# A change to a kernel

A Trainium2 kernel in Tile. Each change is traced through the code before it is run; then its result is given, and at the end why.

## The inputs

From the reference program:

~~~python
D_MODEL = 1024
BATCH = 1
SEQ = 512
DEPTH = 1
D_MIX = 2 * D_MODEL
D_CONV = D_MIX // 2
D_LRU = D_MIX - D_CONV
CONV_GROUPS = 8
LRU_HEADS = 8
LRU_HEAD_DIM = D_LRU // LRU_HEADS
CONV_KERNEL = 31
SHORT_CONV = 4
LRU_C = 8.0
D_IN = 3 * D_CONV + 2 * D_LRU
EPS = 1e-6
N_META = 16
GRID_W = 64
Q_BLOCK = 128
ROPE_THETA = 10000.0
MLA_HEADS = 4
Q_LORA = 256
KV_LORA = 128
NOPE_DIM = 128
ROPE_DIM = 64
V_DIM = 128
QK_DIM = NOPE_DIM + ROPE_DIM
GQA_HEADS = 4
GQA_KV_HEADS = 2
GQA_DIM = 128
AXIAL_HALF = GQA_DIM // 2
MLA_WIDTH = MLA_HEADS * V_DIM
GQA_WIDTH = GQA_HEADS * GQA_DIM
MIX_WIDTH = MLA_WIDTH + GQA_WIDTH
IN_SPLITS = (Q_LORA, KV_LORA, ROPE_DIM, GQA_HEADS * GQA_DIM, GQA_KV_HEADS * GQA_DIM, GQA_KV_HEADS * GQA_DIM)
IN_COLS = sum(IN_SPLITS)
IN_OFFSETS = tuple(int(o) for o in np.cumsum(IN_SPLITS)[:-1])
N_EXPERTS = 32
TOP_K = 4
D_FF = D_MODEL
SWIGLU_LIMIT = 7.0
SWIGLU_ALPHA = 1.702
RMS_EPS = 1e-6
LN_EPS = 1e-5
DEEPNORM_ALPHA = (2.0 * DEPTH) ** 0.25
def setup_inputs(seed=0):
    out = dict(first_inputs(seed))
    for name, value in second_inputs(seed + 1).items():
        if name != "x":
            out[name + "_2"] = value
    return out
def setup_inputs(seed=0):
    import zlib
    import numpy as np
    out = dict(_drawn_inputs(seed))
    spreads = {}
    factors = {'dw_b': 4.444,
     'cln_b': 6.888,
     'pw2_b': 3.803,
     'br': 8.0,
     'bi': 4.67,
     'g_q_a_2': 4.67,
     'g_q_gqa_2': 5.606,
     'g_k_gqa_2': 5.089,
     'b_router_2': 3.538,
     'b_gate_up_2': 8.0,
     'b_down_2': 6.41,
     'ln2_b_2': 2.853}
    for name, (base, spread) in spreads.items():
        noise = np.random.default_rng([zlib.crc32(name.encode()), seed]).standard_normal(out[name].shape)
        drawn = base * np.exp(spread * noise) if base else spread * noise
        out[name] = __import__('jax').numpy.asarray(drawn.astype(out[name].dtype))
    for name, factor in factors.items():
        out[name] = (out[name] * factor).astype(out[name].dtype)
    return out
~~~

## The kernel

This version passes the check below. Parts that the changes do not touch are left out, as marked.

~~~python
from contextlib import ExitStack
import numpy as np
import concourse.bass as bass
import concourse.tile as tile
from concourse import mybir
from concourse._compat import with_exitstack
F32 = mybir.dt.float32
F32R = mybir.dt.float32r
BF16 = mybir.dt.bfloat16
I32 = mybir.dt.int32
AF = mybir.ActivationFunctionType
OP = mybir.AluOpType
PSUM = bass.MemoryType.PSUM
DRAM = bass.MemoryType.DRAM
D = 1024
S = 512
NM = 16
NK = S + NM
HK = NK // 2
# ... lines 20 to 29 left out
def _tables():
# ... lines 31 to 42 left out
    cc, sc = block(col)
    rope = np.stack([np.concatenate([cm, cm]), np.concatenate([sm, sm]),
# ... lines 45 to 47 left out
    sq = np.zeros((128, 5, 128), f)
    sq[:, 0] = np.eye(128, dtype=f)
    sq[p, 1, swap] = 1.0
# ... lines 51 to 57 left out
class Weights:
    def __init__(self, nc, pools, slots):
        self.nc, self.slots = nc, list(slots)
        self.parts = [(pools, f"wpart{i}") for i in range(2)]
        self.todo, self.raw, self.part = [], [], []
    def add(self, *loads, split=True, n=2048):
        self.todo.append((loads, split, n))
    def issue(self):
        if not self.todo:
            return
        loads, split, n = self.todo.pop(0)
        pool, tag = slot = self.slots.pop(0)
        t = pool.tile([128, 2048], F32, tag=tag, name="wraw", bufs=1)
        for view, src in loads:
# ... lines 72 to 76 left out
    def split(self):
        t, s, n, slot = self.raw.pop(0)
        if not s:
            self.part.append((t, slot))
            return
        self.slots.append(slot)
        pool, tag = slot = self.parts.pop(0)
        self.parts.append(slot)
        hi = pool.tile([128, 2048], F32R, tag=tag + "h", name="whi", bufs=1)
        lo = pool.tile([128, 2048], F32R, tag=tag + "l", name="wlo", bufs=1)
        self.nc.scalar.copy(out=hi[:, :n], in_=t[:, :n])
        self.nc.vector.tensor_tensor(out=lo[:, :n], in0=t[:, :n], in1=hi[:, :n].bitcast(F32), op=OP.subtract)
        self.part.append((hi, lo))
        self.issue()
# ... lines 91 to 93 left out
    def ahead(self, n):
        while len(self.part) < n and self.raw:
            self.split()
    def get(self, ahead=1):
        self.ahead(1 + ahead)
        return self.part.pop(0)
@with_exitstack
def block_kernel(ctx, tc, A, out, dbg=None, upto=99):
# ... lines 102 to 104 left out
    def dump(name, ap):
        if name in dbg:
            sp.dma_start(out=dbg[name], in_=ap)
    const = ctx.enter_context(tc.tile_pool(name="const", bufs=1))
    ps = ctx.enter_context(tc.tile_pool(name="ps", bufs=1, space=PSUM))
    dram = ctx.enter_context(tc.tile_pool(name="dram", bufs=1, space=DRAM))
    wp = ctx.enter_context(tc.tile_pool(name="wp", bufs=3))
    msch = ctx.enter_context(ExitStack())
    msch.enter_context(tc.manual_schedule())
    def psa(name="pa", shape=(128, 512)):
        return ps.tile(list(shape), F32, tag="a", name=name, bufs=4)
    def pss(name="pss"):
        return ps.tile([128, 2, 512], F32, tag="s", name=name, bufs=2)
    def mm3(o, l, r, first, last):
        (lh, ll), (rh, rl) = l, r
        pe.matmul(o, lh, rh, start=first, stop=False)
        pe.matmul(o, lh, rl, start=False, stop=False)
        pe.matmul(o, ll, rh, start=False, stop=last)
    def split(pl, src, shape, tag, bufs=None, hi_engine=None):
        hi = pl.tile(shape, F32R, tag=tag + "h", name=tag + "h", bufs=bufs)
        lo = pl.tile(shape, F32R, tag=tag + "l", name=tag + "l", bufs=bufs)
        split_to(hi, lo, src)
        return hi, lo
    def split_to(hi, lo, src):
        act.copy(out=hi, in_=src)
        dve.tensor_tensor(out=lo, in0=src, in1=hi.bitcast(F32), op=OP.subtract)
    def bcast(v, pl, tag, bufs=None):
        t = pl.tile([128, D], F32, tag=tag, name=tag, bufs=bufs)
        pool.dma_start(out=t, in_=bass.AP(tensor=v.tensor, offset=v.offset, ap=[[0, 128], [1, D]]))
        return t
    RAW, RAWX = 2, 6
    W = Weights(nc, wp, [(wp, f"wraw{i}") for i in range(RAW)])
# ... lines 137 to 140 left out
    def kn(k, n):
        return lambda t: t[:, :k * n].rearrange("p (k n) -> p k n", k=k)
    mod_w, w_in, w_out = A["mod_w"][0], A["w_in"][0], A["w_out"][0]
    def add_cols(w, c0, n=256):
        W.add((kn(8, n), w[:, c0:c0 + n].rearrange("(k p) n -> p k n", p=128)), n=8 * n)
    for c in range(8):
        W.add(*[(lambda t, q_=q_: k8(t)[:, :, 128 * q_:128 * q_ + 128],
                 w_in[:, 1024 * q_ + 128 * c:1024 * q_ + 128 * c + 128].rearrange("(k p) n -> p k n", p=128))
                for q_ in range(2)])
    def add_gates(i):
        W.add(*[(lambda t, q_=q_: t[:, 256 * q_:256 * q_ + 256].rearrange("p (h e) -> p h e", h=2),
                 A[w][0, 2 * i:2 * i + 2].rearrange("h p e -> p h e")) for q_, w in enumerate(("wr", "wi"))], split=False)
    for i in range(4):
        add_cols(w_in, 3072 + 256 * i)
        add_cols(w_in, 2048 + 256 * i)
        add_gates(i)
    for i in range(4):
        add_cols(w_in, 4096 + 256 * i)
        W.add((kn(2, 1024), mod_w[256 * i:256 * i + 256, 2048:3072].rearrange("(k p) n -> p k n", p=128)), split=False)
    for i in range(4):
        add_cols(A["pw2_w"][0], 256 * i)
    for i in range(8):
        W.add((kn(2, 1024), w_out[256 * i:256 * i + 256, :].rearrange("(k p) n -> p k n", p=128)))
# ... lines 164 to 189 stand in the diff
    def passes(n):
        p = [(n, *u) for u in G + DN[:2]] if n < NI else []
        return p[:2] + ([(n - 1, *u) for u in DN[2:]] if n else []) + p[2:]
    def add_pass(n, of):
        for e, g, q_ in passes(n):
            gu, dn = of(e)
            w = dn if g == 2 else gu[:, 1024 * g:1024 * g + 1024]
            W.add((kn(2, 1024), w[256 * q_:256 * q_ + 256, :].rearrange("(k p) n -> p k n", p=128)))
    for n in range(NE):
        add_pass(n, lambda e: (w_gu[e], w_dn[e]))
    stA, pX, st = ExitStack(), ExitStack(), ExitStack()
    pB = st.enter_context(tc.tile_pool(name="pB", bufs=1))
    px = pX.enter_context(tc.tile_pool(name="px", bufs=1))
    R = px.tile([128, 4, 128], F32, name="R")
    pool.memset(R, 0.0)
    x_in = A["x"][0]
    xt = [px.tile([128, D], F32, name=f"x{i}") for i in range(4)]
    for i in range(4):
        sp.dma_start(out=xt[i], in_=x_in[128 * i:128 * i + 128, :])
    mod_u = []
    for k in range(8):
        t = px.tile([128, 2048], F32, tag="mraw", name="mraw", bufs=6)
        sp.dma_start(out=t, in_=mod_w[128 * k:128 * k + 128, 0:2048])
        mod_u.append(t)
    Rc = px.tile([8, 128], F32, name="Rc")
    act.dma_start(out=Rc, in_=A["c"][0].rearrange("(r p) -> r p", p=128))
    sq5 = const.tile([128, 5, 128], F32, name="sq5")
    act.dma_start(out=sq5, in_=A["t_sq"])
    ident = sq5[:, 0, :]
    def row_load(i, r0, src):
        pool.dma_start(out=R[r0:r0 + src.shape[0], i, :], in_=src)
    for r0, name in ((0, "norm_g"), (8, "mod_b"), (32, "dw_b"), (40, "cln_g"), (48, "cln_b"), (56, "pw2_b"),
                     (64, "sc_b"), (72, "br"), (80, "bi"), (88, "lam")):
        row_load(0, r0, A[name][0].rearrange("(r p) -> r p", p=128))
    row_load(0, 96, A["sc_w"][0].rearrange("j (r p) -> (j r) p", p=128))
    dw = A["dw_w"][0].rearrange("j (r p) -> (j r) p", p=128)
    row_load(1, 0, dw[0:128])
    row_load(2, 0, dw[128:248])
    row_load(3, 8, A["g_q_a_2"][0].rearrange("(r p) -> r p", p=128))
    for r0, name in ((10, "g_kv_a_2"), (11, "g_q_gqa_2"), (12, "g_k_gqa_2")):
        row_load(3, r0, A[name])
    for r0, name in ((13, "g_o_mla_2"), (17, "g_o_gqa_2")):
        row_load(3, r0, A[name][0].rearrange("(r p) -> r p", p=128))
    W.prefetch()
    eps = const.tile([128, 2], F32, name="eps")
    dve.memset(eps[:, 0:1], EPS)
    dve.memset(eps[:, 1:2], LN_EPS)
    ones = const.tile([128, 128], F32, name="ones")
    dve.memset(ones, 1.0)
    inv1k = const.tile([128, 128], F32, name="inv1k")
    dve.memset(inv1k, 1.0 / D)
    nT = px.tile([128, 8, S], F32, name="nT")
    ss = const.tile([128, 64], F32, name="ss")
    for i in range(4):
        junk = px.tile([128, D], F32, tag="junk", name="junk", bufs=2)
        act.activation(out=junk, in_=xt[i], func=AF.Square, accum_out=ss[:, i:i + 1])
    act.activation(out=ss[:, 4:8], in_=ss[:, 0:4], func=AF.Sqrt, scale=1.0 / D, bias=eps[:, 0:1])
    dve.reciprocal(out=ss[:, 8:12], in_=ss[:, 4:8])
    C = const.tile([128, 4, 128], F32, name="C")
    def columns(i):
        pt = psa("ptr")
        pe.transpose(pt[:, 0:128], R[:, i, :], ident)
        act.copy(out=C[:, i, :], in_=pt[:, 0:128])
    def col(c0, n=1, t=0):
# ... lines 254 to 256 left out
    g_q_a, g_kv_a, g_q_g, g_k_g = col(8, 2, 3), col(10, 1, 3), col(11, 1, 3), col(12, 1, 3)
    g_o = col(13, 8, 3)
# ... lines 259 to 277 left out
    for k in range(8):
        pt = psa("ptx")
        for i in range(4):
            pe.transpose(pt[:, 128 * i:128 * i + 128], xt[i][:, 128 * k:128 * k + 128], ident)
        act.copy(out=nT[:, k, :], in_=pt)
# ... lines 283 to 293 left out
    hh = pB.tile([128, 8, S], F32R, tag="hh", name="hh")
    hl = pB.tile([128, 8, S], F32R, tag="hl", name="hl")
# ... lines 296 to 307 left out
    pA = stA.enter_context(tc.tile_pool(name="pA", bufs=1))
# ... lines 309 to 313 left out
    dve.reciprocal(out=po, in_=po)
# ... lines 315 to 329 left out
    def proj(o, w, m, xs, nk, n):
        (wh, wl) = w
        wv = [t[:, :nk * n].rearrange("p (k n) -> p k n", k=nk) for t in (wh, wl)]
# ... lines 333 to 338 left out
    VV = 13
# ... lines 340 to 342 left out
    def conv31(c):
        v, st_ = vt[c], {}
        def start():
            st_["o"] = acc[:, c, :] if c in POOL_CONV else pss("pc")[:, 0, :]
            act.activation(out=st_["o"], in_=v[:, 30:30 + S], func=AF.Identity, scale=dw_col(30, c),
                           bias=dw_b[:, c:c + 1])
# ... lines 349 to 398 left out
        t, slot = W.get(0)
# ... lines 400 to 415 left out
    t2 = {}
# ... lines 417 to 434 left out
        wg, slot = W.get(0)
# ... lines 436 to 443 left out
    def silu_proj(dst, i, mid=None, beside=None):
        w = W.get(1)
        for m in range(2):
# ... lines 447 to 449 left out
            p_ = psa("pcs")
# ... lines 451 to 457 left out
        silu_proj(scs, i, beside=gate_weights)
# ... lines 459 to 461 left out
    silu_proj(ylru, 0, beside=lambda: gate_acc(0))
    lru_b(range(4))
    silu_proj(ylru, 1, beside=lambda: gate_acc(1))
# ... lines 465 to 484 left out
    dve.tensor_reduce(out=cst[:, 0, :], in_=pst_[:, 0:32].rearrange("p (i c) -> p i c", c=8),
                      axis=mybir.AxisListType.X, op=OP.add)
    act.activation(out=cst[:, 1, :], in_=cst[:, 0, :], func=AF.Sqrt, bias=eps[:, 0:1])
    dve.reciprocal(out=cst[:, 1, :], in_=cst[:, 1, :])
# ... lines 489 to 504 left out
    ch = pB.tile([128, 8, S], F32R, tag="hh", name="ch")
    cl = pB.tile([128, 8, S], F32R, tag="hl", name="cl")
# ... lines 507 to 514 left out
    def yparts(u):
        ys = []
        for n in (2 * u, 2 * u + 1):
            src = yc[:, n, :] if n < 8 else ylru[:, n - 8, :]
            ys.append([pA.tile([128, S + 32], F32R, tag="vv", name="yb", bufs=VV)[:, 0:S] for _ in range(2)])
            split_to(*ys[-1], src)
        return ys
    for i in range(4):
        w = W.get(1)
        pps = [psa("pp"), psa("pp")]
        wv = [t.rearrange("p (k n) -> p k n", k=8) for t in w]
# ... lines 526 to 551 left out
    x2 = pB.tile([128, 4, D], F32, tag="hl", name="x2")
    pool.dma_start(out=x2, in_=x_in.rearrange("(i p) d -> p i d", p=128))
    def ln_stats(pl, src, n, dst, e):
        bs = pl.tile([128, 2, 6], F32, tag="bs", name="bs", bufs=2)
        for q_ in range(2):
            dve.bn_stats(out=bs[:n, q_, :], in_=src[:, 512 * q_:512 * q_ + 512])
        mv = pl.tile([128, 2], F32, tag="mv", name="mv", bufs=2)
        dve.bn_aggr(out=mv[:n], in_=bs[:n])
        act.activation(out=dst[:, 0:1], in_=mv[:n, 1:2], func=AF.Sqrt, bias=eps[:n, e:e + 1])
        dve.reciprocal(out=dst[:, 0:1], in_=dst[:, 0:1])
        dve.scalar_tensor_tensor(out=dst[:, 1:2], in0=mv[:n, 0:1], scalar=-1.0, in1=dst[:, 0:1],
# ... lines 563 to 566 left out
    hm = pB.tile([NM, D], F32, tag="hm", name="hm")
    pool.dma_start(out=hm, in_=A["meta_tokens_2"])
    acc8 = [psa("po0"), psa("po1"), psa("po2"), psa("po3")]
    s2 = [pss("po4"), pss("po5")]
    po = [s2[0], s2[1], acc8[0:2], acc8[2:4]]
    def po_(i, hf):
        return po[i][:, hf, :] if i < 2 else po[i][hf]
    def out_mm(u, w, ys, i):
        for kk in range(2):
            for hf in range(2):
                mm3(po_(i, hf), [t[:, 128 * i:128 * i + 128] for t in ys[kk]],
                    [t[:, 1024 * kk + 512 * hf:1024 * kk + 512 * hf + 512] for t in w], u == 0 and kk == 0,
                    u == 7 and kk == 1)
    for u in range(6):
        w = W.get(1)
# ... lines 582 to 585 left out
        if u == 2:
            ln_stats(pO, hm, NM, ss[0:NM, 16:18], 1)
            dve.tensor_scalar(out=hm, in0=hm, scalar1=ss[0:NM, 16:17], scalar2=ss[0:NM, 17:18], op0=OP.mult, op1=OP.add)
            affine(hm, NM, leg, leb)
    w6, w7 = W.get(1), W.get(0)
    y7 = yparts(7)
    h = pB.tile([128, 4, D], F32, tag="hh", name="h")
    h_d = dram.tile([S, D], F32, name="h_d")
    def emb(i):
        hi_ = h[:, i, :]
        for hf in range(2):
            sl_ = slice(512 * hf, 512 * hf + 512)
            dve.tensor_tensor(out=h[:, i, sl_], in0=po_(i, hf), in1=gb[:, sl_], op=OP.mult)
        dve.tensor_tensor(out=hi_, in0=hi_, in1=x2[:, i, :], op=OP.add)
        junk = pA.tile([128, D], F32, tag="lx", name="junk2")
        act.activation(out=junk, in_=hi_, func=AF.Square, accum_out=ss[:, 20 + i:21 + i])
        act.activation(out=ss[:, 24 + i:25 + i], in_=ss[:, 20 + i:21 + i], func=AF.Sqrt, scale=1.0 / D, bias=eps[:, 0:1])
        dve.reciprocal(out=ss[:, 28 + i:29 + i], in_=ss[:, 24 + i:25 + i])
        dve.scalar_tensor_tensor(out=hi_, in0=hi_, scalar=ss[:, 28 + i:29 + i], in1=fin, op0=OP.mult, op1=OP.mult)
        dump(f"x1_{i}", hi_)
        st_ = ss[:, 32 + 2 * i:34 + 2 * i]
        ln_stats(pO, hi_, 128, st_, 1)
        act.activation(out=hi_, in_=hi_, func=AF.Identity, scale=st_[:, 0:1], bias=st_[:, 1:2])
        affine(hi_, 128, leg, leb)
        pool.dma_start(out=h_d[128 * i:128 * i + 128, :], in_=hi_)
        dump(f"h_{i}", hi_)
    for i in range(4):
        out_mm(6, w6, ys, i)
# ... lines 614 to 630 stand in the diff
        for k in range(8):
            pe.transpose(pt[:, k // 4, 128 * (k % 4):128 * (k % 4) + 128], h[:, i, 128 * k:128 * k + 128], ident)
        src = pt.rearrange("p a (k n) -> p (a k) n", k=4)
        split_to(hT[0][:, :, 128 * i:128 * i + 128], hT[1][:, :, 128 * i:128 * i + 128], src)
    pt = psa("pthm")
    for k in range(8):
# ... lines 637 to 644 stand in the diff
        return p[:, :, 0:HK]
    def w2(t):
        return t.rearrange("p (a n) -> p a n", a=2)
    def zproj(w, n, cols, meta):
        wv = [t[:, :8 * n].rearrange("p (k n) -> p k n", k=8) for t in w]
        if meta:
            o = pss("pz")
            for q_ in range(2):
                for k in range(8):
                    mm3(o[:, q_, 0:HK], [cols(t[:, k, :]) for t in wv],
                        [t[:, k, HK * q_:HK * q_ + HK] for t in hT], k == 0, k == 7)
            return wide(o)
        o = psa("pz")
        for k in range(8):
            mm3(o, [cols(t[:, k, :]) for t in wv], [t[:, k, 0:S] for t in hT], k == 0, k == 7)
        return o
    def cslice(c0):
# ... lines 662 to 671 stand in the diff
            o = psa("psw")
            pe.matmul(o, permr, parts[0], start=True, stop=False)
            pe.matmul(o, permr, parts[1], start=False, stop=True)
            return o
        o = pss("psw")
        for q_ in range(2):
            sl_ = slice(HK * q_, HK * q_ + HK)
            pe.matmul(o[:, q_, 0:HK], permr, parts[0][:, sl_], start=True, stop=False)
            pe.matmul(o[:, q_, 0:HK], permr, parts[1][:, sl_], start=False, stop=True)
        return wide(o)
    def shp(ap, n):
# ... lines 683 to 695 stand in the diff
            while f0 < 128 * i + m:
# ... lines 697 to 884 stand in the diff
    acc_d = dram.tile([S, D], F32, name="acc_d")
    pK = ctx.enter_context(tc.tile_pool(name="pK", bufs=1, side="right"))
    stC = ExitStack()
    pC = stC.enter_context(tc.tile_pool(name="pC", bufs=1))
    l1g = bcast(A["ln1_g_2"], pC, "l1g")
    l1b = bcast(A["ln1_b_2"], pC, "l1b")
    rw = pC.tile([128, 8, NE], F32, tag="rw", name="rw")
    pool.dma_start(out=rw, in_=A["w_router_2"][0].rearrange("(k p) e -> p k e", p=128))
# ... lines 893 to 907 stand in the diff
        act.copy(out=bh, in_=bt)
# ... lines 909 to 916 stand in the diff
    selr = pK.tile([64, NE], F32R, name="selr")
    act.copy(out=selr, in_=sq5[0:64, 4, 33:65])
    aux = pK.tile([128, 4, 2, NE], F32, name="aux")
    for i in range(4):
        dve.tensor_scalar(out=aux[:, i, 0, :], in0=sq5[:, 4, 0:1].to_broadcast([128, NE]), scalar1=128.0 * i - S,
                          scalar2=None, op0=OP.add)
    NT = 40
    lg = pC.tile([128, 4, NT], F32, name="lg")
    dve.memset(lg[:, :, NE:], -3.0e38)
    pl_ = [None]
    def norm1(i):
        hi_ = hr[:, i, :]
        st_ = ss[:, 40 + 2 * i:42 + 2 * i]
        ln_stats(pC, hi_, 128, st_, 1)
        act.activation(out=hi_, in_=hi_, func=AF.Identity, scale=st_[:, 0:1], bias=st_[:, 1:2])
        affine(hi_, 128, l1g, l1b)
        pool.dma_start(out=h1_d[128 * i:128 * i + 128, :], in_=hi_)
    def logits(i):
        hi_ = hr[:, i, :]
        pt = pss("pth1")
        for k in range(8):
            pe.transpose(pt[:, k // 4, 128 * (k % 4):128 * (k % 4) + 128], hi_[:, 128 * k:128 * k + 128], ident)
        hT1 = pC.tile([128, 8, 128], F32, tag="hT1", name="hT1", bufs=2)
        act.copy(out=hT1, in_=pt.rearrange("p a (k n) -> p (a k) n", k=4))
        pl_ = psa("plog")
        for k in range(8):
            pe.matmul(pl_[:, 0:NE], hT1[:, k, :], rw[:, k, :], start=(k == 0), stop=(k == 7))
        dve.tensor_tensor(out=lg[:, i, 0:NE], in0=pl_[:, 0:NE], in1=rb, op=OP.add)
        h2 = pB.tile([128, D], F32, tag="hm", name="h2")
        act.activation(out=h2, in_=hi_, func=AF.Copy, scale=ALPHA)
        pool.dma_start(out=acc_d[128 * i:128 * i + 128, :], in_=h2)
    for hf in range(2):
        sl_ = slice(512 * hf, 512 * hf + 512)
        wa = [t.rearrange("p (k n) -> p k n", k=4) for t in W.get(1)]
        wb = [t.rearrange("p (k n) -> p k n", k=4) for t in W.get(1)]
        for i in range(4):
# ... lines 953 to 959 stand in the diff
            dve.scalar_tensor_tensor(out=hr[:, i, sl_], in0=hr[:, i, sl_], scalar=ALPHA, in1=t1, op0=OP.mult, op1=OP.add)
            if hf:
# ... lines 962 to 967 stand in the diff
    sel, gate, ex = rt[:, 0], rt[:, 1], rt[:, 2]
    for i in range(4):
        dve.max(out=m8[:, i, :], in_=lg[:, i, 0:NE])
    nmx = pC.tile([128, 4], F32, name="nmx")
    dve.tensor_scalar(out=nmx, in0=m8[:, :, 0], scalar1=-1.0, scalar2=None, op0=OP.mult)
    dve.memset(m8[:, :, 4:8], -3.0e38)
    lrep = pC.tile([128, 4, NT], F32, name="lrep")
    for i in range(4):
        dve.match_replace(out=lrep[:, i, :], in_to_replace=m8[:, i, :], in_values=lg[:, i, :], imm_value=-3.1e38)
    dve.tensor_tensor(out=sel, in0=lrep[:, :, 0:NE], in1=lg[:, :, 0:NE], op=OP.not_equal)
    selb = pC.tile([128, 4, NE], BF16, name="selb")
    dve.tensor_copy(out=selb, in_=sel)
    pp_ = psa("ppos")
    for i in range(4):
        for j in range(i + 1):
            pe.matmul(pp_[:, NE * i:NE * i + NE], trib[:, 0 if j == i else 1], selb[:, j, :], start=(j == 0), stop=(j == i))
    for j in range(4):
        pe.matmul(pp_[:, 4 * NE:5 * NE], trib[:, 1], selb[:, j, :], start=(j == 0), stop=(j == 3))
    for i in range(4):
        act.activation(out=ex[:, i, :], in_=lg[:, i, 0:NE], func=AF.Exp, bias=nmx[:, i:i + 1])
    dve.tensor_tensor(out=gate, in0=ex, in1=sel, op=OP.mult)
    gs = pC.tile([128, 4], F32, name="gs")
    dve.tensor_reduce(out=gs, in_=gate, axis=mybir.AxisListType.X, op=OP.add)
    dve.reciprocal(out=gs, in_=gs)
    dve.tensor_tensor(out=aux[:, :, 1, :], in0=gate, in1=gs.unsqueeze(2).to_broadcast([128, 4, NE]), op=OP.mult)
    posb = pK.tile([128, 4, NE], F32, name="posb")
# ... lines 994 to 996 left out
    xg2 = [pK.tile([128, D], F32, name=f"xg{i}") for i in range(2)]
# ... lines 998 to 1000 left out
    def onehot(place):
        oh = pK.tile([128, 4, 128], F32, tag="oh", name="oh", bufs=2)
        dve.tensor_tensor(out=oh, in0=iotab.unsqueeze(1).to_broadcast([128, 4, 128]),
                          in1=place.to_broadcast([128, 4, 128]), op=OP.is_equal)
        return oh
    def rows_at(oh, cols):
        pi_ = psa("pidx")
# ... lines 1008 to 1010 left out
    def rows_of(pi_):
        ix = pK.tile([128, 1], I32, tag="ix", name="ix", bufs=4)
        gt = pK.tile([128, 1], F32, tag="gt", name="gt", bufs=4)
# ... lines 1014 to 1017 left out
        pool.indirect_dma_start(out=xg, out_offset=None, in_=h1_d[:, :],
                                in_offset=bass.IndirectOffsetOnAxis(ap=ix, axis=0),
# ... lines 1020 to 1069 left out
    pM = stM.enter_context(tc.tile_pool(name="pM2", bufs=1))
    SIG7 = float(1.0 / (1.0 + np.exp(-1.702 * 7.0)))
    def pick(onehot_e, kt):
        t = pM.tile([128, 8, NE], F32, tag="pk", name="pk")
# ... lines 1074 to 1082 left out
    def transposed(xg, a):
        pt = psa("pxt")
# ... lines 1085 to 1099 left out
    def act_T(ac, c):
        pt = psa("pat")
# ... lines 1102 to 1141 left out
        for pt in it["pt"]:
# ... lines 1143 to 1147 left out
            it["at"] = [pM.tile([128, 8, 128], F32R, tag=t, name=t) for t in ("ath", "atl")]
# ... lines 1149 to 1159 left out
    def more(n):
        e = [sp.value_load(xt_i[0:1, k:k + 1], min_val=0, max_val=NE - 1) for k in range(NXS)]
        def of(i):
# ... lines 1163 to 1167 left out
    before = {0: [], 1: [(at_parts, -1, 2), (at_parts, -1, 3)], 2: [(place, 2)], 4: [(finish, -1), (gather, 2)],
              5: [(xparts, 1)], 6: [(glu, 0, 0)], 9: [(at_parts, 0, 0), (at_parts, 0, 1)], 10: [(glu, 0, 1)]}
# ... lines 1170 to 1180 left out
    for n in range(NI + 1):
# ... lines 1182 to 1192 left out
        for p, (e, g, q_) in zip(where, passes(n)):
# ... lines 1194 to 1196 left out
            if q_ == 0:
                bias = bgu[:, 1024 * g:1024 * g + 1024] if g < 2 else bdn
# ... lines 1199 to 1202 left out
            acc, src = it["acc"][g], it["xp"] if g < 2 else it["at"]
# ... lines 1204 to 1215 left out
    with tc.For_i(NXS, total, 1) as it:
        with tc.manual_schedule():
# ... lines 1218 to 1240 left out
            for g, (w, bias, src) in enumerate(((gu[:, 0:D], bguf[:, 0:D], xT), (gu[:, D:], bguf[:, D:], xT),
                                                (dn, bdnf, aT))):
                p_ = pss("pg")
# ... lines 1244 to 1298 left out
~~~

## The check

Each version is built for the chip and then run in the instruction-level simulator with its race detector on. The run must end, and the outputs must be finite and agree with the reference within bounds. A version can fail by a data race, a semaphore race, a deadlock, NaN or inf, wrong values, a read of memory that it has not written, or a refusal by the build. The simulator fills memory that was never written with NaN and refuses most reads of bytes that still belong to an earlier tile. Tile gives a tile its slot at its first write; tiles of one tag take their slots in the order in which the code first writes them, while other ready work may be reordered; a deadlock over slots is found when the kernel is built.

## Change 1, to the kernel above

~~~diff
--- before.py
+++ after.py
@@ -164,26 +164,24 @@
     w_in2, w_qb, w_kvb, w_o = A["w_in_2"][0], A["w_q_b_2"][0], A["w_kv_b_2"][0], A["w_o_2"][0]
     def cols_of(w, c0, n):
         return w[:, c0:c0 + n].rearrange("(k p) n -> p k n", p=128)
+    for c0 in (1216, 960, 448, 704):
+        add_cols(w_in2, c0)
     W.add((lambda t: k8(t)[:, :, 0:192], cols_of(w_in2, 256, 192)),
           (lambda t: k8(t)[:, :, 192:256], cols_of(w_in2, 384, 64)))
-    add_cols(w_in2, 960)
     add_cols(w_in2, 0)
-    add_cols(w_in2, 448)
-    add_cols(w_in2, 704)
-    add_cols(w_in2, 1216)
     qb4 = w_qb.rearrange("(k p) (h n) -> k p h n", p=128, h=4)
     W.add(*[(lambda t, k=k: t[:, 768 * k:768 * k + 512].rearrange("p (h n) -> p h n", h=4), qb4[k][:, :, 0:128])
             for k in range(2)],
           *[(lambda t, k=k: t[:, 768 * k + 512:768 * k + 768].rearrange("p (h n) -> p h n", h=4), qb4[k][:, :, 128:192])
             for k in range(2)], n=1536)
     W.add((kn(1, 1024), w_kvb.rearrange("(k p) n -> p k n", p=128)), n=1024)
-    b_gu, b_dn = A["b_gate_up_2"][0], A["b_down_2"][0]
-    for src, n in ((b_gu, 2 * D), (b_dn, D)):
-        W.add(*[(lambda t, q_=q_, n=n: t[32 * q_:32 * q_ + 32, 0:n], src) for q_ in range(2)], split=False)
     for hf in range(2):
         for g in range(2):
             W.add((kn(4, 512), w_o[512 * g:512 * g + 512, 512 * hf:512 * hf + 512]
                    .rearrange("(k p) n -> p k n", p=128)))
+    b_gu, b_dn = A["b_gate_up_2"][0], A["b_down_2"][0]
+    for src, n in ((b_gu, 2 * D), (b_dn, D)):
+        W.add(*[(lambda t, q_=q_, n=n: t[32 * q_:32 * q_ + 32, 0:n], src) for q_ in range(2)], split=False)
     w_gu, w_dn = A["w_gate_up_2"][0], A["w_down_2"][0]
     NI = NE + NXS
     G, DN = [(0, q_) for q_ in range(4)] + [(1, q_) for q_ in range(4)], [(2, q_) for q_ in range(4)]
@@ -614,17 +612,13 @@
         out_mm(7, w7, y7, i)
         emb(i)
     stA.close()
-    st1, stG, stH = ExitStack(), ExitStack(), ExitStack()
+    st1, stH = ExitStack(), ExitStack()
     p1 = st1.enter_context(tc.tile_pool(name="p1", bufs=1))
-    pG = stG.enter_context(tc.tile_pool(name="pG", bufs=1))
+    pG = st1.enter_context(tc.tile_pool(name="pG", bufs=1))
     pH = stH.enter_context(tc.tile_pool(name="pH", bufs=1))
     scr = pB.tile([128, 8, S], F32, tag="hl", name="scr").rearrange("p a b -> p (a b)")
     rope = scr[:, 0:4 * NK].rearrange("p (t n) -> p t n", t=4)
     pool.dma_start(out=rope, in_=A["t_rope"])
-    tmp_at = [0]
-    def tmp():
-        n = tmp_at[0] = (tmp_at[0] + 1) % 3
-        return scr[:, (4 + n) * NK:(5 + n) * NK]
     hT = [pH.tile([128, 8, NK], F32R, tag=t, name=t) for t in ("hTh", "hTl")]
     for i in range(4):
         pt = pss("pth")
@@ -637,8 +631,11 @@
         pe.transpose(pt[:, 16 * k:16 * k + 16], hm[:, 128 * k:128 * k + 128], ident[0:NM, 0:NM])
     split_to(hT[0][:, :, S:], hT[1][:, :, S:], pt[:, 0:128].rearrange("p (k n) -> p k n", k=8))
     scr2 = pB.tile([128, 8, S], F32, tag="hh", name="scr2").rearrange("p a b -> p (a b)")
-    def keep(n):
-        return scr2[:, NK * n:NK * n + NK]
+    free = [scr2[:, NK * n:NK * n + NK] for n in range(7)] + [scr[:, NK * n:NK * n + NK] for n in range(4, 7)]
+    def take():
+        return free.pop(0)
+    def give(*ts):
+        free.extend(ts)
     permr = const.tile([128, 128], F32R, name="permr")
     act.copy(out=permr, in_=sq5[:, 1, :])
     def wide(p):
@@ -662,10 +659,11 @@
         return lambda t: t[:, c0:c0 + 128]
     stat = const.tile([128, 2, 40], F32, name="stat")
     pool.memset(stat, 1.0)
-    def colsum(pst, n0, sq, ntile):
+    sums = psa("sums")
+    def colsum(c0, sq, ntile):
         for i in range(ntile):
             m = 128 if i < 4 else NM
-            pe.matmul(pst[0:m, 8 * i + n0:8 * i + n0 + 1], sq[:, 128 * i:128 * i + m], ones[:, 0:1],
+            pe.matmul(sums[0:m, 8 * i + c0:8 * i + c0 + 1], sq[:, 128 * i:128 * i + m], ones[:, 0:1],
                       start=True, stop=True)
     def swapped(parts, n):
         if n == S:
@@ -683,13 +681,13 @@
         return ap[:, 0:S] if n == S else w2(ap[:, 0:NK])
     def rotate(zc, parts, n, tab):
         sw = swapped(parts, n)
-        t1 = tmp()
+        t1 = take()
+        pool.tensor_tensor(out=zc[:, 0:n], in0=zc[:, 0:n], in1=rope[:, 2 * tab, 0:n], op=OP.mult)
         dve.tensor_tensor(out=shp(t1, n), in0=sw, in1=shp(rope[:, 2 * tab + 1, :], n), op=OP.mult)
-        dve.tensor_tensor(out=zc[:, 0:n], in0=zc[:, 0:n], in1=rope[:, 2 * tab, 0:n], op=OP.mult)
         dve.tensor_tensor(out=zc[:, 0:n], in0=zc[:, 0:n], in1=t1[:, 0:n], op=OP.add)
-    def normed(zc, n0, pst, n):
+        give(t1)
+    def normed(zc, c0):
         o = pss("pbc")
-        of = []
         for i in range(5):
             m = 128 if i < 4 else NM
             f0 = 128 * i
@@ -697,188 +695,213 @@
                 f1 = min(128 * i + m, HK if f0 < HK else NK)
                 q_ = f0 // HK
                 pe.matmul(o[:, q_, f0 - HK * q_:f1 - HK * q_],
-                          stat[0:m, 1, 8 * i + n0:8 * i + n0 + 1].to_broadcast([m, 128]),
+                          stat[0:m, 1, 8 * i + c0:8 * i + c0 + 1].to_broadcast([m, 128]),
                           ident[0:m, f0 - 128 * i:f1 - 128 * i], start=True, stop=True)
                 f0 = f1
         dve.tensor_tensor(out=w2(zc[:, 0:NK]), in0=w2(zc[:, 0:NK]), in1=wide(o), op=OP.mult)
-    def stat_rsqrt(pst, c0, c1, ntile):
+    def stat_rsqrt(c0):
         for lo_, hi_, m in ((0, 4, 128), (4, 5, NM)):
-            if lo_ >= ntile:
-                continue
-            src = pst[0:m, 8 * lo_:8 * hi_].rearrange("p (i c) -> p i c", c=8)[:, :, c0:c1]
-            d0 = stat[0:m, 0, 8 * lo_:8 * hi_].rearrange("p (i c) -> p i c", c=8)[:, :, c0:c1]
-            d1 = stat[0:m, 1, 8 * lo_:8 * hi_].rearrange("p (i c) -> p i c", c=8)[:, :, c0:c1]
+            src, d0, d1 = [t.rearrange("p (i c) -> p i c", c=8)[:, :, c0:c0 + 1] for t in
+                           (sums[0:m, 8 * lo_:8 * hi_], stat[0:m, 0, 8 * lo_:8 * hi_], stat[0:m, 1, 8 * lo_:8 * hi_])]
             act.activation(out=d0, in_=src, func=AF.Sqrt, bias=eps[0:m, 0:1])
             dve.reciprocal(out=d1, in_=d0)
-    def square(src, n, scale):
-        t = tmp()
-        act.activation(out=shp(t, n), in_=src, func=AF.Square, scale=scale)
-        return t
+    def taken(src, n, gain, scale):
+        t = take()
+        act.activation(out=shp(t, n), in_=src, func=AF.Copy, scale=gain)
+        if scale is None:
+            return t
+        sq = take()
+        act.activation(out=shp(sq, n), in_=src, func=AF.Square, scale=scale)
+        return t, sq
     R128 = 128.0 ** -0.5
-    pst = psa("pst")
-    w = W.get(1)
-    pk = zproj(w, 256, cslice(0), True)
-    kvz = keep(0)
-    act.activation(out=w2(kvz), in_=pk, func=AF.Copy, scale=g_kv_a)
-    colsum(pst, 0, square(pk, NK, R128), 5)
-    pk = zproj(w, 256, cslice(128), True)
-    kpe = keep(1)
-    act.copy(out=w2(kpe), in_=pk)
-    w = W.get(1)
-    kg = []
-    for g in range(2):
-        pk = zproj(w, 256, cslice(128 * g), True)
-        t = keep(2 + g)
-        act.activation(out=w2(t), in_=pk, func=AF.Copy, scale=g_k_g)
-        colsum(pst, 1 + g, square(pk, NK, R128), 5)
-        kg.append(t)
-    stat_rsqrt(pst, 0, 3, 5)
-    kr = split(p1, kpe, [128, NK], "kr")
-    rotate(kpe, kr, NK, 0)
-    split_to(kr[0], kr[1], kpe)
-    normed(kvz, 0, None, NK)
-    kvn = split(p1, kvz, [128, NK], "kvn")
-    kgp = []
-    for g in range(2):
-        kp = split(pG, kg[g], [128, NK], f"kgp{g}")
-        rotate(kg[g], kp, NK, 1)
-        normed(kg[g], 1 + g, None, NK)
-        split_to(kp[0], kp[1], kg[g])
-        kgp.append(kp)
-    pst = psa("pst2")
-    w = W.get(1)
-    qa = []
-    for m in range(2):
-        pq = zproj(w, 256, cslice(128 * m), False)
-        t = tmp()
-        act.activation(out=t[:, 0:S], in_=pq, func=AF.Copy, scale=g_q_a[:, m:m + 1])
-        colsum(pst, m, square(pq, S, 1.0 / 16), 4)
-        qa.append(split(p1, t[:, 0:S], [128, S], f"qa{m}"))
-    qgp = []
-    for u in range(2):
-        w = W.get(1)
-        for m in range(2):
-            hd = 2 * u + m
-            pq = zproj(w, 256, cslice(128 * m), False)
-            t = keep(4 + hd % 3)[:, 0:S]
-            act.activation(out=t, in_=pq, func=AF.Copy, scale=g_q_g)
-            colsum(pst, 2 + hd, square(pq, S, R128), 4)
-            qp = split(pG, t, [128, S], f"qg{hd}")
-            rotate(t, qp, S, 1)
-            split_to(qp[0], qp[1], t)
-            qgp.append(qp)
-    dve.tensor_copy(out=stat[:, 0, 0:32].rearrange("p (i c) -> p i c", c=8)[:, :, 0:2],
-                    in_=pst[:, 0:32].rearrange("p (i c) -> p i c", c=8)[:, :, 0:2])
-    qst = const.tile([128, 4, 8], F32, name="qst")
-    sv = stat[:, 0, 0:32].rearrange("p (i c) -> p i c", c=8)
-    dve.tensor_tensor(out=qst[:, :, 0:1], in0=sv[:, :, 0:1], in1=sv[:, :, 1:2], op=OP.add)
-    act.copy(out=qst[:, :, 1:5], in_=pst[:, 0:32].rearrange("p (i c) -> p i c", c=8)[:, :, 2:6])
-    act.activation(out=qst[:, :, 0:5], in_=qst[:, :, 0:5], func=AF.Sqrt, bias=eps[:, 0:1])
-    dve.reciprocal(out=qst[:, :, 0:5], in_=qst[:, :, 0:5])
-    dve.tensor_scalar(out=qst[:, :, 0:1], in0=qst[:, :, 0:1], scalar1=192.0 ** -0.5, scalar2=None, op0=OP.mult)
-    dve.tensor_scalar(out=qst[:, :, 1:5], in0=qst[:, :, 1:5], scalar1=R128, scalar2=None, op0=OP.mult)
-    qsn = const.tile([128, 4, 8], F32, name="qsn")
-    dve.tensor_scalar(out=qsn[:, :, 0:5], in0=qst[:, :, 0:5], scalar1=-1.0, scalar2=None, op0=OP.mult)
-    w = W.get(1)
+    QC = 64
+    kgp, qgp, qa, kr, kvn, wz = [None] * 2, [None] * 4, [None] * 2, [None], [None], [None]
+    def unit(m):
+        if m == 0:
+            wz[0] = W.get(1)
+        return wz[0]
     vg = [pG.tile([128, 5, 256], F32R, tag=t, name=t) for t in ("vgh", "vgl")]
-    for i in range(5):
+    def g_vg(i):
         m = 128 if i < 4 else NM
         pv = psa("pvg")
-        wv = [t.rearrange("p (k n) -> p k n", k=8) for t in w]
+        wv = [t.rearrange("p (k n) -> p k n", k=8) for t in unit(i)]
         for k in range(8):
             mm3(pv[0:m, 0:256], [t[:, k, 128 * i:128 * i + m] for t in hT], [t[:, k, :] for t in wv], k == 0, k == 7)
         split_to(vg[0][0:m, i, :], vg[1][0:m, i, :], pv[0:m, 0:256])
+        yield
+    def g_kg(g):
+        t, sq = taken(zproj(unit(g), 256, cslice(128 * g), True), NK, g_k_g, R128)
+        kp = kgp[g] = split(pG, t, [128, NK], f"kgp{g}")
+        yield
+        colsum(1 + g, sq, 5)
+        give(sq)
+        stat_rsqrt(1 + g)
+        rotate(t, kp, NK, 1)
+        yield
+        normed(t, 1 + g)
+        split_to(kp[0], kp[1], t)
+        give(t)
+    def g_kv():
+        t, sq = taken(zproj(unit(0), 256, cslice(0), True), NK, g_kv_a, R128)
+        yield
+        colsum(0, sq, 5)
+        give(sq)
+        stat_rsqrt(0)
+        yield
+        normed(t, 0)
+        kvn[0] = split(p1, t, [128, NK], "kvn")
+        give(t)
+    def g_kpe():
+        t = taken(zproj(unit(1), 256, cslice(128), True), NK, 1.0, None)
+        kr[0] = split(p1, t, [128, NK], "kr")
+        yield
+        rotate(t, kr[0], NK, 0)
+        split_to(kr[0][0], kr[0][1], t)
+        give(t)
+    def g_qa(m):
+        t, sq = taken(zproj(unit(m), 256, cslice(128 * m), False), S, g_q_a[:, m:m + 1], 1.0 / 16)
+        qa[m] = split(p1, t[:, 0:S], [128, S], f"qa{m}")
+        give(t)
+        yield
+        colsum(QC + m, sq, 4)
+        give(sq)
+    def g_qg(hd):
+        t, sq = taken(zproj(unit(hd % 2), 256, cslice(128 * (hd % 2)), False), S, g_q_g, R128)
+        qp = qgp[hd] = split(pG, t[:, 0:S], [128, S], f"qg{hd}")
+        yield
+        colsum(QC + 2 + hd, sq, 4)
+        give(sq)
+        rotate(t, qp, S, 1)
+        split_to(qp[0], qp[1], t[:, 0:S])
+        give(t)
+    def staggered(gens):
+        live = []
+        while gens or live:
+            if gens:
+                live.insert(0, gens.pop(0))
+            live = [g for g in live if next(g, live) is not live]
+    staggered([g_vg(i) for i in range(5)] + [g_kg(g) for g in range(2)] + [g_qg(hd) for hd in range(4)]
+              + [g_kv(), g_kpe()] + [g_qa(m) for m in range(2)])
     stH.close()
-    wq = W.get(1)
-    wqv = [t[:, 0:1536].rearrange("p (k n) -> p k n", k=2) for t in wq]
-    qr = []
-    for pair in range(2):
+    qst = const.tile([128, 4, 8], F32, name="qst")
+    qsn = const.tile([128, 4, 8], F32, name="qsn")
+    act.copy(out=qst, in_=sums[:, QC:QC + 32].rearrange("p (i c) -> p i c", c=8))
+    dve.tensor_tensor(out=qst[:, :, 1:2], in0=qst[:, :, 0:1], in1=qst[:, :, 1:2], op=OP.add)
+    act.activation(out=qst[:, :, 1:6], in_=qst[:, :, 1:6], func=AF.Sqrt, bias=eps[:, 0:1])
+    dve.reciprocal(out=qst[:, :, 1:6], in_=qst[:, :, 1:6])
+    dve.tensor_scalar(out=qst[:, :, 1:2], in0=qst[:, :, 1:2], scalar1=192.0 ** -0.5, scalar2=None, op0=OP.mult)
+    dve.tensor_scalar(out=qst[:, :, 2:6], in0=qst[:, :, 2:6], scalar1=R128, scalar2=None, op0=OP.mult)
+    dve.tensor_scalar(out=qsn[:, :, 1:6], in0=qst[:, :, 1:6], scalar1=-1.0, scalar2=None, op0=OP.mult)
+    pP = st1.enter_context(tc.tile_pool(name="pP", bufs=1, side="right"))
+    wqv = [t[:, 0:1536].rearrange("p (k n) -> p k n", k=2) for t in W.get(0)]
+    wkv = [t[:, 0:1024] for t in W.get(0)]
+    qr, qn_, kn_, vm = [None] * 2, [None] * 4, [None] * 4, [None] * 2
+    def g_qr(pair):
         pq = psa("pqr")
         for k in range(2):
-            lhs = [t[:, k, 512 + 128 * pair:640 + 128 * pair] for t in wqv]
-            mm3(pq, lhs, [qa[k][0], qa[k][1]], k == 0, k == 1)
-        t = tmp()
-        t2 = tmp()
-        act.copy(out=t[:, 0:S], in_=pq)
-        qp = split(p1, t[:, 0:S], [128, S], f"qr{pair}")
-        sw = swapped(qp, S)
-        dve.tensor_tensor(out=t2[:, 0:S], in0=sw, in1=rope[:, 1, 0:S], op=OP.mult)
-        dve.tensor_tensor(out=t[:, 0:S], in0=t[:, 0:S], in1=rope[:, 0, 0:S], op=OP.mult)
-        dve.tensor_tensor(out=t[:, 0:S], in0=t[:, 0:S], in1=t2[:, 0:S], op=OP.add)
+            mm3(pq, [t[:, k, 512 + 128 * pair:640 + 128 * pair] for t in wqv], qa[k], k == 0, k == 1)
+        t = taken(pq, S, 1.0, None)
+        qp = qr[pair] = split(p1, t[:, 0:S], [128, S], f"qr{pair}")
+        yield
+        rotate(t, qp, S, 0)
         split_to(qp[0], qp[1], t[:, 0:S])
-        qr.append(qp)
-    pP = st1.enter_context(tc.tile_pool(name="pP", bufs=1, side="right"))
-    o = pB.tile([128, 8, S], F32, tag="hl", name="o")
-    pso = psa("pso")
-    P = {}
-    def scores(hd, parts, sc):
-        for i in range(4):
-            s_ = pss("psc")
-            for q_ in range(2):
-                kk = slice(HK * q_, HK * q_ + HK)
-                for n, (qp, kp, p0_, p1_) in enumerate(parts):
-                    mm3(s_[:, q_, 0:HK], [t[p0_:p1_, 128 * i:128 * i + 128] for t in qp],
-                        [t[p0_:p1_, kk] for t in kp], n == 0, n == len(parts) - 1)
-            mx = const.tile([128, 4], F32, tag="mx", name="mx", bufs=4)
-            pp = pP.tile([128, NK], F32, tag="P", name="P", bufs=6)
-            dve.tensor_reduce(out=mx[:, 0:1], in_=wide(s_), axis=mybir.AxisListType.XY, op=OP.max)
-            dve.tensor_scalar(out=mx[:, 1:2], in0=mx[:, 0:1], scalar1=qsn[:, i, sc:sc + 1], scalar2=None, op0=OP.mult)
-            act.activation(out=w2(pp), in_=wide(s_), func=AF.Exp, scale=qst[:, i, sc:sc + 1], bias=mx[:, 1:2],
-                           accum_out=mx[:, 2:3])
-            dve.reciprocal(out=mx[:, 3:4], in_=mx[:, 2:3])
-            dve.tensor_scalar(out=pp, in0=pp, scalar1=mx[:, 3:4], scalar2=None, op0=OP.mult)
-            P[hd, i] = pp
-    def values(hd, v, c0):
-        po_ = psa("pov")
-        for kt in range(5):
-            m = 128 if kt < 4 else NM
-            pt = psa("ptp")
-            for i in range(4):
-                pe.transpose(pt[0:m, 128 * i:128 * i + 128], P[hd, i][:, 128 * kt:128 * kt + m], ident)
-            th = pP.tile([128, S], F32R, tag="PTh", name="PTh", bufs=3)
-            tl = pP.tile([128, S], F32R, tag="PTl", name="PTl", bufs=3)
-            split_to(th[0:m], tl[0:m], pt[0:m])
-            mm3(po_, [t[0:m, kt, c0:c0 + 128] for t in v], [th[0:m], tl[0:m]], kt == 0, kt == 4)
-        sq = pP.tile([128, S], F32, tag="osq", name="osq", bufs=1)
-        act.activation(out=sq, in_=po_, func=AF.Square, scale=512.0 ** -0.5)
-        dve.tensor_scalar(out=o[:, hd, :], in0=po_, scalar1=g_o[:, hd:hd + 1], scalar2=None, op0=OP.mult)
-        for i in range(4):
-            pe.matmul(pso[:, 8 * i + hd:8 * i + hd + 1], sq[:, 128 * i:128 * i + 128], ones[:, 0:1],
-                      start=True, stop=True)
-    for hd in range(4):
-        scores(4 + hd, [(qgp[hd], kgp[hd // 2], 0, 128)], 1 + hd)
-        values(4 + hd, vg, 128 * (hd // 2))
-    stG.close()
-    pM = st1.enter_context(tc.tile_pool(name="pM", bufs=1))
-    wkv = [t[:, 0:1024] for t in W.get(0)]
-    vm = [pM.tile([128, 5, S], F32R, tag=t, name=t) for t in ("vmh", "vml")]
-    for i in range(5):
-        m = 128 if i < 4 else NM
-        pv = psa("pvm")
-        mm3(pv[0:m], [t[:, 128 * i:128 * i + m] for t in kvn],
-            [t.rearrange("p (h n) -> p h n", h=4)[:, :, 128:256] for t in wkv], True, True)
-        split_to(vm[0][0:m, i, :], vm[1][0:m, i, :], pv[0:m])
-    for hd in range(4):
+        give(t)
+    def latent_values(pair):
+        vm[pair] = [p1.tile([128, 5, 256], F32R, tag=t, name=t) for t in ("vmh", "vml")] if pair == 0 else \
+            [pG.tile([128, 5, 256], F32R, tag=t, name=t) for t in ("vgh", "vgl")]
+        for i in range(5):
+            m = 128 if i < 4 else NM
+            pv = psa("pvm")
+            o_ = pv[0:m, 0:256]
+            mm3(o_, [t[:, 128 * i:128 * i + m] for t in kvn[0]],
+                [t.rearrange("p (h n) -> p h n", h=4)[:, 2 * pair:2 * pair + 2, 128:256] for t in wkv], True, True)
+            split_to(vm[pair][0][0:m, i, :], vm[pair][1][0:m, i, :], o_)
+    def latent_head(hd):
         pq = psa("pqn")
         for k in range(2):
             mm3(pq, [t[:, k, 128 * hd:128 * hd + 128] for t in wqv], qa[k], k == 0, k == 1)
-        qn = split(pM, pq, [128, S], "qn", bufs=2)
+        qn_[hd] = split(pG, pq, [128, S], f"qg{hd}")
         pk = pss("pkn")
         for q_ in range(2):
             mm3(pk[:, q_, 0:HK], [t[:, 256 * hd:256 * hd + 128] for t in wkv],
-                [t[:, HK * q_:HK * q_ + HK] for t in kvn], True, True)
-        kn_ = [pM.tile([128, NK], F32R, tag=t, name=t, bufs=2) for t in ("knh", "knl")]
-        act.copy(out=w2(kn_[0]), in_=wide(pk))
-        dve.tensor_tensor(out=w2(kn_[1]), in0=wide(pk), in1=w2(kn_[0]).bitcast(F32), op=OP.subtract)
-        b0 = 64 * (hd % 2)
-        scores(hd, [(qn, kn_, 0, 128), (qr[hd // 2], kr, b0, b0 + 64)], 0)
-        values(hd, vm, 128 * hd)
-    for hd in range(8):
-        dump(f"o{hd}", o[:, hd, :])
+                [t[:, HK * q_:HK * q_ + HK] for t in kvn[0]], True, True)
+        kn_[hd] = [pG.tile([128, NK], F32R, tag=f"kgp{hd % 2}{t}", name="kn") for t in "hl"]
+        act.copy(out=w2(kn_[hd][0]), in_=wide(pk))
+        dve.tensor_tensor(out=w2(kn_[hd][1]), in0=wide(pk), in1=w2(kn_[hd][0]).bitcast(F32), op=OP.subtract)
+    P = {}
+    def scores(hd, i):
+        if hd >= 4:
+            parts, sc = [(qgp[hd - 4], kgp[(hd - 4) // 2], 0, 128)], hd - 2
+        else:
+            b0 = 64 * (hd % 2)
+            parts, sc = [(qn_[hd], kn_[hd], 0, 128), (qr[hd // 2], kr[0], b0, b0 + 64)], 1
+        s_ = pss("psc")
+        for q_ in range(2):
+            kk = slice(HK * q_, HK * q_ + HK)
+            for n, (qp, kp, p0_, p1_) in enumerate(parts):
+                mm3(s_[:, q_, 0:HK], [t[p0_:p1_, 128 * i:128 * i + 128] for t in qp],
+                    [t[p0_:p1_, kk] for t in kp], n == 0, n == len(parts) - 1)
+        mx = const.tile([128, 4], F32, tag="mx", name="mx", bufs=4)
+        pp = pP.tile([128, NK], F32, tag="P", name="P", bufs=8)
+        dve.tensor_reduce(out=mx[:, 0:1], in_=wide(s_), axis=mybir.AxisListType.XY, op=OP.max)
+        dve.tensor_scalar(out=mx[:, 1:2], in0=mx[:, 0:1], scalar1=qsn[:, i, sc:sc + 1], scalar2=None, op0=OP.mult)
+        act.activation(out=w2(pp), in_=wide(s_), func=AF.Exp, scale=qst[:, i, sc:sc + 1], bias=mx[:, 1:2],
+                       accum_out=mx[:, 2:3])
+        dve.reciprocal(out=mx[:, 3:4], in_=mx[:, 2:3])
+        dve.tensor_scalar(out=pp, in0=pp, scalar1=mx[:, 3:4], scalar2=None, op0=OP.mult)
+        P[hd, i] = pp
+    PT = {}
+    def probs_T(hd, kt):
+        m = 128 if kt < 4 else NM
+        pt = psa("ptp")
+        for i in range(4):
+            pe.transpose(pt[0:m, 128 * i:128 * i + 128], P[hd, i][:, 128 * kt:128 * kt + m], ident)
+        PT[kt] = [pP.tile([128, S], F32R, tag=t, name=t, bufs=3)[0:m] for t in ("PTh", "PTl")]
+        split_to(*PT[kt], pt[0:m])
+    o2 = pP.tile([128, 2, S], F32, name="o2")
+    po_ = [None]
+    def values(hd, kt):
+        m = 128 if kt < 4 else NM
+        v, c0 = (vg, 128 * ((hd - 4) // 2)) if hd >= 4 else (vm[hd // 2], 128 * (hd % 2))
+        if kt == 0:
+            po_[0] = psa("pov")
+        mm3(po_[0], [t[0:m, kt, c0:c0 + 128] for t in v], PT.pop(kt), kt == 0, kt == 4)
+    def weighed(hd):
+        g = hd // 4
+        act.activation(out=osp[0][:, hd, :], in_=po_[0], func=AF.Copy, scale=g_o[:, hd:hd + 1])
+        dve.scalar_tensor_tensor(out=osp[1][:, hd, :], in0=po_[0], scalar=g_o[:, hd:hd + 1],
+                                 in1=osp[0][:, hd, :].bitcast(F32), op0=OP.mult, op1=OP.subtract)
+        sq = o2[:, g, :] if hd % 4 == 0 else pP.tile([128, S], F32, tag="osq", name="osq", bufs=2)
+        act.activation(out=sq, in_=po_[0], func=AF.Square, scale=512.0 ** -0.5)
+        if hd % 4:
+            pool.tensor_tensor(out=o2[:, g, :], in0=o2[:, g, :], in1=sq, op=OP.add)
+    heads = [4, 5, 6, 7, 0, 1, 2, 3]
+    q0, q1 = g_qr(0), g_qr(1)
+    for i, g in enumerate((q0, q1, q0, q1)):
+        next(g, None)
+        scores(heads[0], i)
+    osp = [pB.tile([128, 8, S], F32R, tag=t, name=n) for t, n in (("hl", "osh"), ("hh", "osl"))]
+    latent_values(0)
+    beside = {2: [(latent_head, 0)], 3: [(latent_head, 1)], 4: [(latent_head, 2)], 5: [(latent_head, 3), (latent_values, 1)],
+              6: [(W.ahead, 1)], 7: [(W.ahead, 2)]}
+    for s_, hd in enumerate(heads):
+        for kt in range(5):
+            probs_T(hd, kt)
+            if kt < 4 and s_ < 7:
+                scores(heads[s_ + 1], kt)
+            if kt:
+                values(hd, kt - 1)
+        for f, a in beside.get(s_, []):
+            f(a)
+        values(hd, 4)
+        weighed(hd)
+    pso = psa("pso")
+    for g in range(2):
+        for i in range(4):
+            pe.matmul(pso[:, 2 * i + g:2 * i + g + 1], o2[:, g, 128 * i:128 * i + 128], ones[:, 0:1],
+                      start=True, stop=True)
     rst = const.tile([128, 4, 2], F32, name="rst")
-    dve.tensor_reduce(out=rst, in_=pso[:, 0:32].rearrange("p (i g n) -> p i g n", i=4, g=2),
-                      axis=mybir.AxisListType.X, op=OP.add)
-    act.activation(out=rst, in_=rst, func=AF.Sqrt, bias=eps[:, 0:1])
+    act.activation(out=rst, in_=pso[:, 0:8].rearrange("p (i g) -> p i g", i=4), func=AF.Sqrt, bias=eps[:, 0:1])
     dve.reciprocal(out=rst, in_=rst)
     st1.close()
     h1_d = dram.tile([S, D], F32, name="h1_d")
@@ -893,15 +916,15 @@
     rb = pC.tile([128, NE], F32, tag="rb", name="rb")
     v_ = A["b_router_2"]
     pool.dma_start(out=rb, in_=bass.AP(tensor=v_.tensor, offset=v_.offset, ap=[[0, 128], [1, NE]]))
-    hr = pB.tile([128, 4, D], F32, tag="hh", name="hr")
+    hr = pC.tile([128, 4, D], F32, name="hr")
     pool.dma_start(out=hr, in_=h_d.rearrange("(i p) d -> p i d", p=128))
+    W.parts.append((pK, "wpart2"))
     bgu = pK.tile([64, 2 * D], F32R, tag="bgu", name="bgu")
     bdn = pK.tile([64, D], F32R, tag="bdn", name="bdn")
-    for dst, n in ((bgu, 2 * D), (bdn, D)):
+    def biases(dst, n):
         bt, slot = W.get(0)
         bt = bt[0:64, 0:n]
-        W.parts.append(W.parts.pop(0))
-        bh = wp.tile([128, 2 * D], F32R, tag=W.parts[-1][1] + "h", name="bh", bufs=1)[0:64, 0:n]
+        bh = pC.tile([64, 2 * D], F32R, tag="bh", name="bh", bufs=1)[:, 0:n]
         if n > D:
             lin = bt.rearrange("p (n two) -> p n two", two=2)[:, :, 1]
             dve.tensor_scalar(out=lin, in0=lin, scalar1=1.0, scalar2=None, op0=OP.add)
@@ -909,8 +932,6 @@
         act.copy(out=dst[0:32, :], in_=bh[0:32, :].bitcast(F32))
         dve.tensor_tensor(out=dst[32:64, :], in0=bt[32:64, :], in1=bh[32:64, :].bitcast(F32), op=OP.subtract)
         W.release(slot)
-    W.parts.append((pK, "wpart2"))
-    osp = [split(pC, o[:, k, :], [128, S], f"os{k}") for k in range(8)]
     trib = pC.tile([128, 2, 128], BF16, name="trib")
     dve.tensor_copy(out=trib[:, 0], in_=sq5[:, 2])
     dve.memset(trib[:, 1], 1.0)
@@ -953,7 +974,7 @@
             pa, pb = psa("pwa"), psa("pwb")
             for g, (p_, w) in enumerate(((pa, wa), (pb, wb))):
                 for k in range(4):
-                    mm3(p_, [t[:, 128 * i:128 * i + 128] for t in osp[4 * g + k]], [t[:, k, :] for t in w], k == 0, k == 3)
+                    mm3(p_, [t[:, 4 * g + k, 128 * i:128 * i + 128] for t in osp], [t[:, k, :] for t in w], k == 0, k == 3)
             t1 = pC.tile([128, 512], F32, tag="t1", name="t1", bufs=3)
             act.activation(out=t1, in_=pa, func=AF.Copy, scale=rst[:, i, 0:1])
             dve.scalar_tensor_tensor(out=t1, in0=pb, scalar=rst[:, i, 1:2], in1=t1, op0=OP.mult, op1=OP.add)
@@ -962,6 +983,8 @@
                 norm1(i)
                 if i:
                     logits(i - 1)
+                if i < 2:
+                    biases(*((bgu, 2 * D), (bdn, D))[i])
     logits(3)
     m8 = pC.tile([128, 4, 8], F32, name="m8")
     rt = pC.tile([128, 3, 4, NE], F32, name="rt")
~~~

### Trace

1. Hunks in order.
- Hunk 1: weight queue becomes `w_in2` 1216, 960, 448, 704, 256/384, 0, then `w_qb`, `w_kvb`, four `w_o` units, two bias units.
- Hunk 2: `pG` lives until `st1.close()`; `tmp` is removed.
- Hunk 3: `free` holds 7 slices of `scr2` (tag `hh`) and 3 of `scr` (tag `hl`).
- Hunk 4: one PSUM tile `sums` (tag `a`, 4 slots) takes every column sum.
- Hunk 5: `rotate` uses `take`/`give`; one multiply moves to `pool`.
- Hunk 6: staggered projections, `qst` copied from `sums`, pipelined heads, reuse of `pG` tags, `osp` in `hl`/`hh`, `o2`, two `W.ahead` calls.
- Hunks 7 to 10: `hr` and `bh` move to `pC`; `W.parts.append((pK, "wpart2"))` moves up; `osp` is reindexed; `biases` runs inside `hf == 1`.

2. Do the gets match the queue? `unit(0)` is called by `g_vg(0)`, `g_kg(0)`, `g_qg(0)`, `g_qg(2)`, `g_kv`, `g_qa(0)`: 1216, 960, 448, 704, 256/384, 0. `g_kpe` calls `unit(1)` and keeps the kv unit. Each unit is read only before a generator's first `yield`, so the look-ahead split overwrites a unit whose matmuls are already issued. The order agrees.

3. Does `free` run dry? It starts at 10 and the newest generator runs first. Round of kg0: 8. Round of kg1: 6, then kg0 gives `sq`: 7. Round of qg0: 5, kg1 gives 1, kg0 gives 1: 7. Round of qg1: 5, qg0 gives 2, kg1 gives 1: 8. `rotate` borrows one more and returns it. The low point is near 5 of 10.

4. New operands. `pool.tensor_tensor` works on `zc`, `rope`, `o2`, `sq`, all SBUF. `weighed` gives VectorE one PSUM input, `po_[0]`, and the SBUF `osp[0]`. `o2[:, g, :]` is first written at heads 4 and 0, which lead their groups in `heads`. These are legal, and `o2` is written before it is read.

5. Reused tags. Scores of head `heads[s_ + 1]` issue in step `s_`. `kgp0` is last read in step 0 and rewritten at step 2; `kgp1` is last read in the `kt` loop of step 2 and rewritten at step 3; `kn_[0]` is read in step 3 and rewritten at step 4; `kn_[1]` is read in step 4 and rewritten at step 5. `vg` is last read in step 3, and `vm[1]` is written at step 5 for step 6. `P` needs 4 + 4 = 8 slots and has `bufs=8`. `rope` is last read by `q1`, before `weighed` first writes `osp`. Every rewrite follows its last reader.

6. SBUF per partition. `p1` 24832 + 10240 = 35072; `pG` 35072; `pP` 16896 + 12288 + 4096 + 4096 = 37376; `wp` 49152; `pB` 36864; printed `const` about 8000. The total is about 201500 against about 212800 bytes. `pC` gains 16384 + 8192 and loses 32768. The printed tiles fit; tiles in lines left out cannot be added.

7. Who writes what `act.copy(out=qst, in_=sums[:, QC:QC + 32]...)` reads? It reads columns 64 to 95 on 128 partitions. `colsum(QC + m, sq, 4)` writes 64 + 8i + {0, 1}; `colsum(QC + 2 + hd, sq, 4)` writes 64 + 8i + {2..5}. The key sums reach column 8·4 + 2 = 34. Columns 70, 71, 78, 79, 86, 87, 94, 95 have no writer under `sums`. The Trainium skill, PSUM — Partial Sum Buffer, states that a first matmul clears written-bits over the bank and leaves the data. The removed code read only `[:, :, 0:2]` and `[:, :, 2:6]`. Earlier `a` tiles such as `acc8` filled all 512 columns of the four slots. This read therefore takes an earlier tile's bytes, a fault met only once the simulator runs.

8. Part slots through `w_o`. Call the two slots a and b. `split` does `self.parts.pop(0)` and appends the same slot.
- `g_qa(0)`'s `get(1)` splits `w_qb` into a; the second `W.get(0)` splits `w_kvb` into b. `parts` = [a, b].
- Step 6, `W.ahead(1)`: `w_o` unit 0 goes to a; `wqv` was last read at step 5. Step 7, `W.ahead(2)`: unit 1 goes to b; `wkv` was last read at step 5. `parts` = [a, b] again.
- The append gives [a, b, wpart2].
- `hf = 0`: `wa = W.get(1)` finds two parts and pops unit 0. `wb = W.get(1)` finds one part, so `ahead(2)` splits unit 2, and `pop(0)` returns a, not `wpart2`.
In the passing code no `w_o` unit was split before the append, so units 0, 1, 2 took a, b, `wpart2`. Now `self.nc.scalar.copy(out=hi[:, :n], ...)` and the VectorE subtract for `lo` ask for tags with `bufs=1` that `wa` holds, before any matmul on `wa` is written.

9. Does that wait close a cycle? `wa` is released after the matmuls of `i = 3`. The loop takes `pa, pb` from tag `a`: i = 0 uses two slots, i = 1 the other two. For i = 2 a slot of i = 0 must be freed, by `act.activation(out=t1, in_=pa, ...)` or `dve.scalar_tensor_tensor(out=t1, in0=pb, ...)`. In code order both stand behind the blocked copy and the blocked subtract on their engines. The PSUM page of the Trainium skill states that the ScalarE and VectorE queues are strict FIFO and that matmuls complete in program order. The cycle is: copy waits for `wa`, `wa` waits for the i = 2 and i = 3 matmuls, those wait for a bank, the bank waits for a reader queued behind the copy.

10. Is code order kept there? A free scheduler could place the `t1` readers ahead of the copy and the cycle would open. This region lies after `msch.enter_context(tc.manual_schedule())`, and no printed line closes `msch` before it. What that mode fixes, the Trainium skill does not say. The code itself depends on hand order: `staggered` and `beside` interleave work by position, and `W.get(0)` stands wherever two units are held with two slots, as in `w6, w7 = W.get(1), W.get(0)`. That supports per-engine code order without proving it.

11. Remaining places. At `hf = 1`, unit 3 goes to b after `wb` is finished; the next `get(1)` queues the unsplit `b_gu`, which `biases` pops at i = 0, and `b_dn` follows at i = 1. `osp[:, 4 * g + k]` holds latent heads 0 to 3 and grouped heads 4 to 7, matching `rst[:, i, g]` from `pso` column 2i + g, with all 8 columns written. `qst` index `sc` is 1 for latent heads and 2 to 5 for grouped heads, as computed.

12. Weighing. Two faults stand. The stale read of step 7 is certain on any schedule that reaches the simulator. The slot cycle of steps 8 and 9 holds if the manual schedule keeps code order, and a slot deadlock is reported at build, before anything is simulated. Step 10 makes kept order the likelier reading, so the forecast is a deadlock found at build, with the stale PSUM read as the failure if the scheduler opens the cycle.

Verdict before the run: it deadlocks (chance of passing: 4 in 100).

### Result

The version deadlocked.

~~~text
DeadlockException: Deadlock detected!
Tile wraw_5327 (needed by I-5328, InstDMACopy from kernel.py::72) is waiting for a slot of tag 'wraw1' of pool 'wp' (bufs=1); all of that tag's slots are held by wraw_5194.
Tile whi_5323 (needed by I-5325, InstTensorCopy from kernel.py::87) is waiting for a slot of tag 'wpart0h' of pool 'wp' (bufs=1); all of that tag's slots are held by whi_5190.
Tile pwa_5390 (needed by I-5392, InstMatmult from kernel.py::120) is waiting for a slot of tag 'a' of pool 'ps' (bufs=4); all of that tag's slots are held by pwa_5330, pwa_5360, pwb_5331, pwb_5361.
If the tiles on a line above must be live at the same time, raise bufs= for their tag or give some of them another tag.
  line 1318, in kernel: with tile.TileContext(nc) as tc:
~~~

## Why change 1 failed

Another version passed the same check. Against the failing version (the hunks that bear on the fault; one other is left out):

~~~diff
--- before.py
+++ after.py
@@ -918,7 +918,7 @@
     pool.dma_start(out=rb, in_=bass.AP(tensor=v_.tensor, offset=v_.offset, ap=[[0, 128], [1, NE]]))
     hr = pC.tile([128, 4, D], F32, name="hr")
     pool.dma_start(out=hr, in_=h_d.rearrange("(i p) d -> p i d", p=128))
-    W.parts.append((pK, "wpart2"))
+    W.parts.insert(0, (pK, "wpart2"))
     bgu = pK.tile([64, 2 * D], F32R, tag="bgu", name="bgu")
     bdn = pK.tile([64, D], F32R, tag="bdn", name="bdn")
     def biases(dst, n):
~~~

The third `w_o` unit is split into the part slot that `wa` still holds. By the code, `split` takes `self.parts.pop(0)` and appends the same slot. The new `W.ahead` calls at steps 6 and 7 split units 0 and 1 into the two `wp` slots, so `W.parts.append((pK, "wpart2"))` leaves the new slot third in line. At `hf = 0`, `wb = W.get(1)` splits unit 2 into `wpart0h` (`bufs=1`).

The message gives the cycle. The copy I-5325 waits for `whi_5190`, which is `wa` and is read through `i = 3`. The matmul I-5392 of `i = 2` needs a slot of tag `a`, and the two `pwa`/`pwb` pairs hold all four. Their `t1` readers are written behind the blocked copy and subtract. The Trainium skill, PSUM — Partial Sum Buffer, states that the ScalarE and VectorE queues are strict FIFO. The `wraw1` wait follows, as `wraw_5194` is likely that copy's source.

In the original kernel no `w_o` unit was split before the same append, so unit 2 met `wpart2`. `W.parts.insert(0, (pK, "wpart2"))` cures the fault: unit 2 takes the free slot, and unit 3 takes `wa`'s slot after the `hf = 0` matmuls.

The trace's second fault, the read of eight unwritten `sums` columns, is not touched by the printed hunk; whether the hunk left out removes it is not shown, and its failure alone is not run.

On a chip. The build stops while the instructions are being ordered, so no program exists and nothing reaches a chip.

The trace in hindsight. The forecast was right. Steps 8 and 9 decided it: the rotation of `W.parts` put unit 2 on `wa`'s slot, and the third `pa` found all four `a` slots held, as the message lists.

Step 10 rested on an inference about `tc.manual_schedule()` and on left-out lines that might close `msch`. The result settles that the `t1` readers were not moved ahead of the blocked copy at this place. Step 6 could not add tiles from left-out lines; the passing version, which differs in one further hunk not printed, shows that the space suffices for that version. Step 7's refusal of the stale read, called "certain" in step 12, is not run, because the build stopped first.

To carry over. When a change moves weight look-ahead earlier, or moves the line that adds a slot to a rotating list of `bufs=1` tags, replay the list to each `get` and check that the slot popped is not held by a unit whose matmuls are still to be written. If it is, check whether those matmuls need PSUM slots freed by readers queued behind the blocked write.
